# A change to a kernel

A Trainium2 kernel in raw Bass. Each change is traced through the code before it is run; then its result is given, and at the end why.

## The inputs

From the reference program:

~~~python
D_MODEL = 1024
BATCH = 1
SEQ = 256
DEPTH = 2
CHUNK = 64
N_EVEN = (DEPTH + 1) // 2
N_ODD = DEPTH // 2
EPS = 1e-6
NEG_INF = -1e30
HEAD_DIM = 64
A_HEADS = 8
A_KV_HEADS = 2
A_GROUP = A_HEADS // A_KV_HEADS
A_WINDOW = 128
A_WIN_CHUNKS = A_WINDOW // CHUNK
B_HEADS = 8
B_LEFT_CHUNKS = 8
B_MAX_REL = 256
A_Q_W = A_HEADS * HEAD_DIM
A_KV_W = A_KV_HEADS * HEAD_DIM
B_W = B_HEADS * HEAD_DIM
IN_W = A_Q_W + 2 * A_KV_W + 3 * B_W
IN_SPLITS = [A_Q_W, A_Q_W + A_KV_W, A_Q_W + 2 * A_KV_W, A_Q_W + 2 * A_KV_W + B_W, A_Q_W + 2 * A_KV_W + 2 * B_W]
MIX_W = A_Q_W + B_W
C_HEADS = 16
C_Q_LORA = 384
C_KV_LORA = 256
C_NOPE = 64
C_ROPE = 32
C_QK = C_NOPE + C_ROPE
C_V = 64
ROPE_THETA = 10000.0
Q_BLOCK = 128
D_FF = 2816
N_EXPERTS = 8
TOP_K = 2
EXPERT_FF = 3584
kernel_name = "hybrid_chunk_causal_swa_u2_mla_moe"
~~~

The reference program's inputs, by name, type and shape:

~~~text
x: float32 [1, 256, 1024]
ev_attn_norm: float32 [1, 1024]
ev_w_in: float32 [1, 1024, 2304]
ev_a_q_norm: float32 [1, 64]
ev_a_k_norm: float32 [1, 64]
ev_a_sinks: float32 [1, 8]
ev_b_q_norm: float32 [1, 64]
ev_b_k_norm: float32 [1, 64]
ev_b_rel_bias: float32 [1, 8, 513]
ev_w_out: float32 [1, 1024, 1024]
ev_ffn_norm: float32 [1, 1024]
ev_w_gate: float32 [1, 1024, 2816]
ev_w_up: float32 [1, 1024, 2816]
ev_w_down: float32 [1, 2816, 1024]
od_attn_norm: float32 [1, 1024]
od_w_dq: float32 [1, 1024, 384]
od_q_a_norm: float32 [1, 384]
od_w_uq: float32 [1, 384, 1536]
od_w_dkv: float32 [1, 1024, 288]
od_kv_a_norm: float32 [1, 256]
od_w_ukv: float32 [1, 256, 2048]
od_q_norm: float32 [1, 96]
od_k_norm: float32 [1, 96]
od_w_o: float32 [1, 1024, 1024]
od_ffn_norm: float32 [1, 1024]
od_router: float32 [1, 1024, 8]
od_e_gate: float32 [1, 8, 1024, 3584]
od_e_up: float32 [1, 8, 1024, 3584]
od_e_down: float32 [1, 8, 3584, 1024]
~~~

## The kernel

This version passes the check below. Parts that the changes do not touch are left out, as marked.

~~~python
from contextlib import ExitStack
import numpy as np
import concourse.bass as bass
from concourse import mybir
ALU = mybir.AluOpType
ACT = mybir.ActivationFunctionType
AX = mybir.AxisListType
F32 = mybir.dt.float32
F32R = mybir.dt.float32r
I32 = mybir.dt.int32
U32 = mybir.dt.uint32
P = 128
D = 1024
KD = D // P
SEQ = 256
TB = SEQ // P
CHUNK = 64
# ... lines 18 to 23 left out
C_HEADS, C_NOPE, C_ROPE, C_V = 16, 64, 32, 64
C_QK = C_NOPE + C_ROPE
# ... lines 26 to 32 left out
NW = 512
# ... lines 34 to 44 left out
CHUNKS = (2, 2, 2, 1)
# ... lines 46 to 49 left out
G_FWD = {0: 0, 1: KD, 2: 2 * KD, 3: 3 * KD}
# ... lines 51 to 55 left out
def gain_rows(inputs):
# ... lines 57 to 63 left out
    for row, name in ((G_CQ, "od_q_norm"), (G_CK, "od_k_norm")):
        g[row, 0:C_NOPE] = inputs[name][0, 0:C_NOPE]
    return g
def constants():
# ... lines 68 to 71 left out
    for b, at, keys in ((0, 0, P), (1, P, 2 * P)):
        q = (b * P + np.arange(P))[:, None]
        k = np.arange(keys)[None, :]
        qc, kc = q // CHUNK, k // CHUNK
        c[:, C_DIST + at:C_DIST + at + keys] = np.where((kc <= qc) & (kc >= qc - 1), -np.abs(q - k), NEG)
        c[:, C_MASK + at:C_MASK + at + keys] = np.where(kc <= qc, 0.0, NEG)
# ... lines 78 to 86 left out
def plan(w):
    pieces, quarters = [], []
    def add(stage, src, nk, n, place, kind="", c=0):
        per = 2 if n <= NW else 1
        first = len(quarters)
        for k in range(0, nk, per):
            quarters.append((len(pieces), k, min(per, nk - k)))
        pieces.append(dict(stage=stage, src=src, nk=nk, n=n, place=place, kind=kind, c=c, per=per,
                           q0=first, q1=len(quarters)))
# ... lines 96 to 113 left out
    small += [("uq", cols(w["w_uq"], j * NW, NW), Q_LORA // P, NW) for j in range(3)]
# ... lines 115 to 119 left out
    return pieces, quarters
# ... lines 121 to 132 left out
def trunk(nc, a, out):
# ... lines 134 to 137 left out
    pieces, quarters = plan(weights)
# ... lines 139 to 144 left out
    for p in pieces:
        p["turn"] = uses[p["place"]]
        uses[p["place"]] += 1
    stage_pieces = lambda s: [n for n, p in enumerate(pieces) if p["stage"] == s]
    with ExitStack() as ctx:
# ... lines 150 to 169 left out
        gq = sb("gq", [P, C_QK])
        gk = sb("gk", [P, C_QK])
        sinks = sb("sinks", [P, A_HEADS])
        eps = sb("eps", [P, 1])
        ss = sb("ss", [P, 68])
        rt = sb("rt", [P, 68])
        rinv = sb("rinv", [P, 68])
        nmax = sb("nmax", [P, 2, 4])
        mx = sb("mx", [P, 2, 2])
        esum = sb("esum", [P, 2, 4])
        den = sb("den", [P, 2, 2])
        kr = sb("kr", [P, TB, C_ROPE])
        ident = cst[:, C_ID:C_ID + P]
        NORM = 66
        scratch = ring[:, 5:7, :].rearrange("p a b -> p (a b)")
        proj = scratch[:, 0:TB * IN_W].rearrange("p (t n) -> p t n", t=TB)
        kv = scratch[:, 0:4096].rearrange("p (t n) -> p t n", t=TB)
        qc = scratch[:, 4096:7168].rearrange("p (t n) -> p t n", t=TB)
        kbuf = scratch[:, 7168:7168 + KBUFS * TB * C_QK].rearrange("p (b t n) -> p b t n", b=KBUFS, t=TB)
        hf = h[:, :, :].rearrange("p t n -> p (t n)")
        gsf = gs[:, :, :].rearrange("p t n -> p (t n)")
        acf = act_t[:, :, :].rearrange("p t n -> p (t n)")
        qkT = hf[:, 0:1024].rearrange("p (b n) -> p b n", b=2)
        sc = [hf[:, 1024:1024 + LANES], hf[:, 1024 + LANES:1024 + 2 * LANES], acf[:, 0:LANES]]
        pn = gsf[:, 0:2 * LANES].rearrange("p (b n) -> p b n", b=2)
        pT = y[:, 0:2 * LANES].rearrange("p (b n) -> p b n", b=2)
        turned_k = acf[:, 0:TB * C_ROPE].rearrange("p (t n) -> p t n", t=TB)
        turned_q = acf.rearrange("p (t h n) -> p t h n", t=TB, h=C_HEADS)
        rope_q, rope_k = (y[:, c:c + 2 * TB * C_ROPE].rearrange("p (t n) -> p t n", t=TB)
                          for c in (TB * Q_LORA, TB * Q_LORA + 2 * TB * C_ROPE))
        bias0 = scratch[:, 4608:4608 + B_HEADS * P].rearrange("p (h n) -> p h n", h=B_HEADS)
        bias1 = scratch[:, 5632:5632 + 2 * B_HEADS * P].rearrange("p (h n) -> p h n", h=B_HEADS)
        lat = y[:, 0:TB * Q_LORA].rearrange("p (t n) -> p t n", t=TB)
        lkv = gsf[:, 0:TB * (KV_LORA + C_ROPE)].rearrange("p (t n) -> p t n", t=TB)
        bank = [ctx.enter_context(nc.psum_tensor(f"bank{i}", [P, NW], F32)) for i in range(8)]
        arrived = [sem(f"arrived{i}") for i in range(RING)]
        first_arrived = [sem(f"first_arrived{j}") for j in range(4)]
        hi_ready = sem("hi_ready")
        lo_ready = sem("lo_ready")
        quarter_used = sem("quarter_used")
        x_loaded = [sem("x_loaded_0"), sem("x_loaded_1")]
        consts_loaded = sem("consts_loaded")
        tables_loaded = sem("tables_loaded")
        rows_loaded = sem("rows_loaded")
        gains_loaded = sem("gains_loaded")
        ones_set = sem("ones_set")
        eps_set = sem("eps_set")
        gains_turned = sem("gains_turned")
        gain_cols_ready = sem("gain_cols_ready")
# ... lines 219 to 227 left out
        copied_dve = sem("copied_dve")
        x_added = sem("x_added")
        squared = sem("squared")
        head_ss = sem("head_ss")
        head_sqrt = sem("head_sqrt")
        head_rinv = sem("head_rinv")
        queries_ready = sem("queries_ready")
# ... lines 235 to 241 left out
        qk_turned = sem("qk_turned")
# ... lines 243 to 262 left out
        lin = []
        na = nd = 0
        for s in ("in", "out", "dq", "dkv", "uq", "ukv", "o"):
            for j, n in enumerate(stage_pieces(s)):
                add = s in ("out", "o")
                na, nd = na + (not add), nd + (not add)
                lin.append(dict(stage=s, piece=n, j=j, n=pieces[n]["n"], add=add, na=na, nd=nd))
        dest = {"in": lambda t, j, n: proj[:, t, j * NW:j * NW + n], "dq": lambda t, j, n: lat[:, t, :],
                "dkv": lambda t, j, n: lkv[:, t, :], "uq": lambda t, j, n: qc[:, t, j * NW:j * NW + n],
                "ukv": lambda t, j, n: kv[:, t, j * NW:j * NW + n]}
        stage_lin = lambda s: [(i, c) for i, c in enumerate(lin) if c["stage"] == s]
        def sources(g):
# ... lines 275 to 285 left out
            return (lambda t: qc[:, t, c * C_QK:(c + 1) * C_QK],
                    lambda t: kbuf[:, g % KBUFS, t, :],
                    lambda t: kv[:, t, c * 128 + C_NOPE:(c + 1) * 128], C_QK)
# ... lines 289 to 348 left out
        FACTOR = {"in": (NORM, rinv_ready, 1), "dq": (NORM, rinv_ready, 3), "dkv": (NORM, rinv_ready, 3),
                  "uq": (2, lat_rinv, 1), "ukv": (64, lat_rinv, 2)}
# ... lines 351 to 353 left out
        def _(sp):
            sp.dma_start(cst[:, 0:C_DIST], const[:, 0:C_DIST]).then_inc(consts_loaded, 16)
            for half in range(2):
# ... lines 357 to 359 left out
                for j in (2 * half, 2 * half + 1):
                    sp.dma_start(ring[:, 0, j * QUARTER:(j + 1) * QUARTER].rearrange("p (k n) -> p k n", k=2),
                                 pieces[0]["src"][:, 2 * j:2 * j + 2, :]).then_inc(first_arrived[j], 16)
            for n, p in enumerate(pieces):
# ... lines 364 to 366 left out
                before = [m for m in range(n) if pieces[m]["place"] == p["place"]]
                if before:
                    sp.wait_ge(lo_ready, pieces[before[-1]]["q1"])
                if p["stage"] == "ffn" and p["place"] >= 5 and all(pieces[m]["stage"] != "ffn" for m in before):
# ... lines 371 to 373 left out
            def load(e, i, kind, c, part):
                at = sum(CHUNKS[:c]) * NW
                rows = D // CHUNKS[c]
                if kind == "down":
                    src = a["od_e_down"][0, bass.ds(e, 1), at + part * NW:at + (part + 1) * NW, :].rearrange(
                        "o (k p) n -> p (o k) n", p=P)
                else:
                    src = a["od_e_" + kind][0, bass.ds(e, 1), part * rows:(part + 1) * rows,
                                            at:at + CHUNKS[c] * NW].rearrange("o (k p) n -> p (o k) n", p=P)
                dst = ring[:, i % RING, :].rearrange("p (k n) -> p k n", k=src.shape[1])
                sp.dma_start(dst, src).then_inc(arrived[i % RING], 16)
            for i, (kind, c, part) in enumerate(order):
                if i < RING:
                    before = [m for m in range(len(pieces)) if pieces[m]["place"] == i]
                    sp.wait_ge(lo_ready, pieces[before[-1]]["q1"])
# ... lines 389 to 414 left out
        def experts_pe(pe, three, turn_norm):
# ... lines 416 to 450 left out
            def quarter(s, q):
# ... lines 452 to 454 left out
                for m in range(2):
                    wh, wl = (at[place_of(q)][:, 4 * m:4 * m + 4, :] for at in (e_hi_at, e_lo_at))
# ... lines 457 to 504 left out
        def _(pe):
            normed = {stage_pieces(s)[0]: n for n, s in enumerate(("in", "ffn", "dq"))}
# ... lines 507 to 510 left out
            def product(q, dst, s_hi, s_lo):
                n, k0, kn = quarters[q]
                p = pieces[n]
# ... lines 514 to 516 left out
                for k in range(k0, k0 + kn):
                    for t in range(TB):
                        for o in range(0, p["n"], NW):
                            m = min(NW, p["n"] - o)
                            at = (k - k0) * p["n"] + o
                            mm = three(dst(t, o // NW)[:, 0:m], s_hi(k, t), s_lo(k, t),
                                       w_hi[:, q % SPLITS, at:at + m], w_lo[:, q % SPLITS, at:at + m],
# ... lines 524 to 526 left out
            def flags(p, k):
                if p["kind"] != "down":
                    return k == 0, k == p["nk"] - 1
                lastc = max(x["c"] for x in pieces if x["kind"] == "down")
# ... lines 531 to 533 left out
            def turn_norm(n):
                for b in range(4):
# ... lines 536 to 539 left out
                    for kk in range(2):
                        for t in range(TB):
                            k = 2 * b + kk
                            at = kk * SEQ + t * P
                            mm = pe.transpose(bank[b][:, at:at + P], xres[:, t, k * P:(k + 1) * P], ident)
                    mm.then_inc(hT_turned, 1)
            def projection(stage, s_hi, s_lo):
                for i, c in stage_lin(stage):
                    if i >= 2:
                        prev = lin[i - 2]
                        pe.wait_ge(copied_act, prev["na"])
                        pe.wait_ge(copied_dve, prev["nd"])
                    p = pieces[c["piece"]]
                    for q in range(p["q0"], p["q1"]):
                        product(q, lambda t, half: bank[4 + 2 * (i % 2) + t], s_hi, s_lo)
            def attention(g0, g1):
                for i in range(g0, g1 + 5):
                    if i < g1:
# ... lines 558 to 566 left out
                    if g0 <= j < g1:
# ... lines 568 to 577 left out
                    if g0 <= j < g1:
# ... lines 579 to 584 left out
                    if g0 <= j < g1:
# ... lines 586 to 593 left out
            def ffn():
                chunks = max(pieces[n]["c"] for n in stage_pieces("ffn")) + 1
                width = [min(NW, D_FF - c * NW) for c in range(chunks)]
                def turn(c):
                    pe.wait_ge(hidden_ready, c + 1)
                    for b in range(width[c] // P):
                        for t in range(TB):
                            at = (b % 2) * SEQ + t * P
                            mm = pe.transpose(bank[2 * (c % 2) + b // 2][:, at:at + P],
                                              act_t[:, t, b * P:(b + 1) * P], ident)
                    mm.then_inc(hidden_turned, 1)
                for n in stage_pieces("ffn"):
                    p = pieces[n]
# ... lines 607 to 616 left out
                    for q in range(p["q0"], p["q1"]):
# ... lines 618 to 628 left out
            pe.wait_ge(queries_ready, 1)
            attention(0, HEADS0)
            pe.wait_ge(o_lo, HEADS0)
            projection("out", sT(hT_hi), sT(hT_lo))
            turn_norm(1)
            ffn()
            turn_norm(2)
            projection("dq", sT(hT_hi), sT(hT_lo))
            projection("dkv", sT(hT_hi), sT(hT_lo))
            pe.wait_ge(copied_act, lin[stage_lin("dkv")[-1][0]]["na"])
            pe.wait_ge(copied_dve, lin[stage_lin("dkv")[-1][0]]["nd"])
            for k in range(5):
                for t in range(TB):
                    src = lat[:, t, k * P:(k + 1) * P] if k < 3 else lkv[:, t, (k - 3) * P:(k - 2) * P]
                    mm = pe.transpose(bank[k // 2][:, (k % 2) * SEQ + t * P:(k % 2) * SEQ + (t + 1) * P],
                                      src, ident)
            mm.then_inc(lat_turned, 1)
            pe.wait_ge(lat_lo, 5)
# ... lines 647 to 653 stand in the diff
            experts_pe(pe, three, turn_norm)
        def eights(ap):
            return ap.rearrange("p (a n) -> p a n", a=8)
        def experts_act(act, norm):
            act.wait_ge(gain_row_loaded, 32)
            act.activation(aT_hi[:, 0, 0:KD * N_EXP], router, ACT.Copy)\
               .then_inc(e_once, 1)
            norm(3)
            act.activation(rt[:, 0:1], eps[:, 0:1], ACT.Exp)
            act.wait_ge(h_ready, 1)
            act.dma_start(h_rows.rearrange("(t p) d -> p t d", p=P), h[:, :, :]).then_inc(h_stored, 16)
            act.wait_ge(mask_ready, 1)
            act.activation(route[:, 13, 0:TB], route[:, 12, 0:TB], ACT.Exp).then_inc(e_once, 1)
            act.wait_ge(route_ready, 1)
            over = act.value_load(ids[0:1, 3:4], min_val=0, max_val=OVER)
            slots = over + N_EXP
            act.wait_ge(idx_ready, 1)
            act.activation(gate_cur, gate_next, ACT.Copy).then_inc(gate_taken, 1)
# ... lines 672 to 677 left out
            act.activation(rt[:, 1:2], eps[:, 0:1], ACT.Silu)
# ... lines 679 to 686 left out
            with act.Fori(0, slots) as s:
# ... lines 688 to 700 left out
                for i, (kind, c, part) in enumerate(order):
# ... lines 702 to 706 left out
                    if kind == "gate" and whole:
# ... lines 708 to 710 left out
                        for m in range(CHUNKS[c]):
                            o = act.activation(gsf[:, m * NW:(m + 1) * NW], bank[m][:, :], ACT.Silu)
# ... lines 713 to 720 left out
                for half in range(2):
                    o = act.activation(ye[:, half * NW:(half + 1) * NW], bank[4 + half][:, :], ACT.Copy,
                                       scale=gate_cur)
# ... lines 724 to 728 left out
        def _(act):
# ... lines 730 to 735 left out
            def split_to(q1):
                while split[0] < min(q1, NQ):
                    q = split[0]
                    n, k0, kn = quarters[q]
                    p = pieces[n]
                    if n == 0:
                        act.wait_ge(first_arrived[q], 16)
                    elif k0 == 0:
                        act.wait_ge(arrived[p["place"]], 16 * (p["turn"] + 1))
                    if q >= SPLITS:
                        act.wait_ge(quarter_used, q - SPLITS + 1)
                    m = kn * p["n"]
                    at = k0 * p["n"]
                    act.activation(w_hi[:, q % SPLITS, 0:m], ring[:, p["place"], at:at + m], ACT.Copy)\
                       .then_inc(hi_ready, 1)
                    split[0] += 1
            def load_rows():
# ... lines 753 to 757 left out
                act.dma_start(gq[:, :], a["od_q_norm"].to_broadcast([P, C_QK])).then_inc(rows_loaded, 16)
                act.dma_start(gk[:, :], a["od_k_norm"].to_broadcast([P, C_QK])).then_inc(rows_loaded, 16)
            def norm(n):
                if n == 0:
                    act.dma_start(g_rows[:, :], a["gains"]).then_inc(gains_loaded, 16)
                    act.wait_ge(eps_set, 1)
                    act.activation(rt[:, 0:1], eps[:, 0:1], ACT.Sqrt)
                    split_to(1)
                    act.wait_ge(gain_cols_ready, 1)
                for k in range(KD):
                    if n == 0 and k % 2 == 0 and k:
                        split_to(k // 2 + 1)
                    if k % 2 == 0:
                        act.wait_ge(hT_turned, 4 * n + k // 2 + 1)
                    act.activation(hT_hi[:, k, :], bank[k // 2][:, (k % 2) * SEQ:(k % 2 + 1) * SEQ], ACT.Copy,
                                   scale=g_cols[:, G_FWD[n] + k:G_FWD[n] + k + 1]).then_inc(hT_hi_ready, 1)
# ... lines 774 to 780 left out
                for t in range(TB):
                    sq = act.activation(h[:, t, :], xres[:, t, :], ACT.Square, accum_out=ss[:, NORM + t:NORM + t + 1])
                link(sq)
                act.activation(rt[:, NORM:NORM + TB], ss[:, NORM:NORM + TB], ACT.Sqrt, bias=eps[:, 0:1],
                               scale=1.0 / D).then_inc(norm_sqrt, 1)
            def projection(stage, then=None):
                for i, c in stage_lin(stage):
                    p = pieces[c["piece"]]
                    for q in range(p["q0"], p["q1"]):
                        split_to(q + LEAD)
                    if not c["add"]:
                        act.wait_ge(quarter_used, p["q1"])
                        scale = 1.0
                        if stage in FACTOR:
                            col, ready, n = FACTOR[stage]
                            act.wait_ge(ready, n)
                            scale = rinv[:, col:col + 1]
                        act.activation(dest[stage](0, c["j"], c["n"]), bank[4 + 2 * (i % 2)][:, 0:c["n"]],
                                       ACT.Copy, scale=scale).then_inc(copied_act, 1)
                    if then is not None:
                        then(c["j"], lin[i])
            def attention(g0, g1):
                act.wait_ge(rows_loaded, 48)
                for i in range(g0, g1 + 5):
                    if i < g1:
                        w = sources(i)[3]
                        q_col, k_col = ((G_AQ, G_AK) if i < A_HEADS else (G_BQ, G_BK) if i < HEADS0
                                        else (G_CQ, G_CK))
                        act.wait_ge(qk_turned, i + 1)
                        for at, col in ((0, q_col), (SEQ, k_col)):
# ... lines 811 to 816 stand in the diff
                        b = j % 2
                        act.activation(sc[j % 3][:, 0:P], sc[j % 3][:, 0:P], ACT.Exp, bias=nmax[:, b, 0:1],
                                       accum_out=esum[:, b, 0:1])
                        e = act.activation(sc[j % 3][:, P:LANES], sc[j % 3][:, P:LANES], ACT.Exp, bias=nmax[:, b, 1:2],
                                           accum_out=esum[:, b, 1:2])
                        if j < A_HEADS:
                            e = act.activation(esum[:, b, 2:4], nmax[:, b, 0:2], ACT.Exp,
                                               bias=sinks[:, j:j + 1])
                        e.then_inc(exp_ready, 1)
                    j = i - 4
                    if g0 <= j < g1:
                        act.wait_ge(p_turned, j + 1)
                        act.activation(pT[:, j % 2, :], bank[4 + j % 2][:, 0:LANES], ACT.Copy)\
                           .then_inc(pT_ready, 1)
                    j = i - 5
# ... lines 832 to 837 stand in the diff
                    c = p["c"]
                    if p["kind"] == "down" and p["q1"] == pieces[stage_pieces("ffn")[-1]]["q1"]:
                        turned(c)
                    for q in range(p["q0"], p["q1"]):
                        split_to(q + LEAD)
                    if p["kind"] == "gate":
                        act.wait_ge(quarter_used, p["q1"])
                        act.wait_ge(rinv_ready, 2)
                        for t in range(TB):
                            s = act.activation(gs[:, t, 0:p["n"]], bank[gate_bank(c) + t][:, 0:p["n"]], ACT.Silu,
                                               scale=rinv[:, NORM + t:NORM + t + 1])
                        s.then_inc(silu_ready, 1)
                    if p["kind"] == "up" and c == 0 or p["kind"] == "down" and c < ffn_chunks - 2:
                        turned(c if p["kind"] == "up" else c + 1)
            ffn_chunks = (D_FF + NW - 1) // NW
            def turned(c):
                act.wait_ge(hidden_turned, c + 1)
                for m in range(min(NW, D_FF - c * NW) // (2 * P)):
                    o = act.activation(aT_hi[:, 2 * m:2 * m + 2, :].rearrange("p a n -> p (a n)"),
# ... lines 857 to 859 left out
            def in_squares(j, chunk):
                if j in (1, 3):
                    act.wait_ge(copied_act, chunk["na"])
                    act.wait_ge(copied_dve, chunk["nd"])
                if j == 1:
                    for t in range(TB):
                        act.activation(hf[:, 640 * t:640 * t + 640], proj[:, t, 0:A_V], ACT.Square)\
                           .then_inc(squared, 1)
                if j == 2:
                    act.wait_ge(head_ss, 1)
                    act.activation(rt[:, 0:20], ss[:, 0:20], ACT.Sqrt, bias=eps[:, 0:1], scale=1.0 / HD)\
                       .then_inc(head_sqrt, 1)
                if j == 3:
                    for t in range(TB):
                        act.activation(hf[:, 1024 * t:1024 * t + 1024], proj[:, t, B_Q:B_V], ACT.Square)\
                           .then_inc(squared, 1)
                if j == 4:
                    act.wait_ge(head_ss, 2)
                    act.activation(rt[:, 20:52], ss[:, 20:52], ACT.Sqrt, bias=eps[:, 0:1], scale=1.0 / HD)\
                       .then_inc(head_sqrt, 1)
# ... lines 880 to 888 left out
            for k in range(5):
                col = G_QA + k
                act.activation(aT_hi[:, k, :], bank[k // 2][:, (k % 2) * SEQ:(k % 2 + 1) * SEQ], ACT.Copy,
                               scale=g_cols[:, col:col + 1]).then_inc(lat_hi, 1)
            act.wait_ge(copied_dve, lin[stage_lin("dkv")[-1][0]]["nd"])
            act.wait_ge(copied_act, lin[stage_lin("dkv")[-1][0]]["na"])
            for t in range(TB):
                act.activation(hf[:, 0:Q_LORA], lat[:, t, :], ACT.Square, accum_out=ss[:, 2 + t:3 + t])
                link(act.activation(hf[:, 384:384 + KV_LORA], lkv[:, t, 0:KV_LORA], ACT.Square,
                                    accum_out=ss[:, 4 + t:5 + t]))
                link(act.activation(hf[:, 0:C_ROPE], lkv[:, t, KV_LORA:], ACT.Square,
                                    accum_out=ss[:, 64 + t:65 + t]))
            act.activation(rt[:, 2:4], ss[:, 2:4], ACT.Sqrt, bias=eps[:, 0:1], scale=1.0 / Q_LORA)
            act.activation(rt[:, 4:6], ss[:, 4:6], ACT.Sqrt, bias=eps[:, 0:1], scale=1.0 / KV_LORA)\
               .then_inc(lat_ss, 1)
            projection("uq")
            act.wait_ge(lat_rinv, 2)
            first_ukv = pieces[stage_pieces("ukv")[0]]["q0"]
            split_to(first_ukv + 3)
            act.wait_ge(copied_dve, lin[stage_lin("uq")[-1][0]]["nd"])
            act.wait_ge(copied_act, lin[stage_lin("uq")[-1][0]]["na"])
            act.activation(hf[:, 0:16 * C_QK], qc[:, 0, :], ACT.Square).then_inc(squared, 1)
            for i, c in stage_lin("ukv"):
                j = c["j"]
                act.wait_ge(quarter_used, first_ukv + j + 1)
                act.activation(kv[:, 0, j * NW:(j + 1) * NW], bank[4 + 2 * (i % 2)][:, :], ACT.Copy,
                               scale=rinv[:, 64:65]).then_inc(copied_act, 1)
                if j == 0:
                    split_to(first_ukv + 4)
                    act.activation(gsf[:, 0:10 * C_QK], qc[:, 1, 0:10 * C_QK], ACT.Square).then_inc(squared, 1)
                    act.activation(y[:, 0:6 * C_QK], qc[:, 1, 10 * C_QK:], ACT.Square).then_inc(squared, 1)
                act.wait_ge(copied_act, c["na"])
                act.wait_ge(copied_dve, c["nd"])
                for t in range(TB):
                    nope = kv[:, t, j * NW:(j + 1) * NW].rearrange("p (h n) -> p h n", h=4)[:, :, 0:C_NOPE]
                    at = 1536 + t * 4 * C_NOPE if j == 0 else (2 * (j - 1) + t) * 4 * C_NOPE
                    if j == 1 and t == 0:
                        act.wait_ge(head_ss, 3)
                    o = act.activation(hf[:, at:at + 4 * C_NOPE].rearrange("p (h n) -> p h n", h=4), nope,
                                       ACT.Square)
                o.then_inc(squared, 1)
                if j == 1:
# ... lines 931 to 939 stand in the diff
        def rope(eng, v, turned, table, link):
            half = C_ROPE // 2
            heads = [P, C_HEADS, half]
            o = None
            for at in (0, half):
                o = eng.tensor_tensor(turned[:, :, at:at + half], v[:, :, half - at:C_ROPE - at],
                                      table[:, C_ROPE + at:C_ROPE + at + half].unsqueeze(1).to_broadcast(heads),
                                      ALU.mult)
            link(o)
            link(eng.tensor_tensor(v, v, table[:, 0:C_ROPE].unsqueeze(1).to_broadcast([P, C_HEADS, C_ROPE]),
                                   ALU.mult))
            return eng.tensor_tensor(v, v, turned, ALU.add)
        def experts_dve(dve, norm, link):
            R = lambda i: route[:, i, :].rearrange("p (t e) -> p t e", e=N_EXP)
            dve.wait_ge(gain_row_loaded, 32)
            dve.wait_ge(e_once, 1)
            dve.tensor_tensor(aT_lo[:, 0, 0:KD * N_EXP], router, aT_hi[:, 0, 0:KD * N_EXP].bitcast(F32), ALU.subtract)
            norm(3)
            for t in range(TB):
                o = dve.scalar_tensor_tensor(h[:, t, :], xres[:, t, :], rinv[:, NORM + t:NORM + t + 1], acf[:, 0:D],
# ... lines 960 to 972 left out
            for n, (src, hot, top) in enumerate(((1, 2, 10), (3, 4, 11))):
                m = route[:, top, 0:TB]
                first = route[:, top, TB:2 * TB]
                link(dve.tensor_reduce(m, R(src), AX.X, ALU.max))
                link(dve.tensor_tensor(R(5), R(src), wide(m), ALU.is_equal))
                link(dve.tensor_tensor(R(5), R(5), R(14), ALU.mult))
                link(dve.tensor_reduce(first, R(5), AX.X, ALU.min))
# ... lines 980 to 1008 left out
            link(dve.tensor_reduce(ids_f[:, 3:4], cnt[:, 1, :], AX.X, ALU.add))
# ... lines 1010 to 1036 left out
            with dve.Fori(0, slots) as s:
# ... lines 1038 to 1042 left out
                def turned(c):
                    dve.wait_ge(e_aT_hi, s * NCH + (c + 1))
                    for part in range(CHUNKS[c]):
                        at = slice(part * NW, (part + 1) * NW)
                        o = dve.tensor_tensor(eT_lo[:, at], bank[6 + part][:, :], eT_hi[:, at].bitcast(F32),
                                              ALU.subtract)
                    o.then_inc(e_aT_lo, 1)
                for i, (kind, c, part) in enumerate(order):
# ... lines 1051 to 1055 left out
                    if kind == "up" and whole:
                        dve.wait_ge(quarter_used, s * EQ + (NQ + 4 * (i + 1)))
                        dve.wait_ge(e_silu, s * NCH + (c + 1))
                        for m in range(CHUNKS[c]):
                            at = slice(m * NW, (m + 1) * NW)
                            o = dve.tensor_tensor(y[:, at], gsf[:, at], bank[2 + m][:, :], ALU.mult)
# ... lines 1062 to 1080 left out
        def _(dve):
# ... lines 1082 to 1091 left out
            def split_to(q1):
                while split[0] < min(q1, NQ):
                    q = split[0]
                    n, k0, kn = quarters[q]
                    p = pieces[n]
                    m = kn * p["n"]
                    at = k0 * p["n"]
                    dve.wait_ge(hi_ready, q + 1)
                    dve.tensor_tensor(w_lo[:, q % SPLITS, 0:m], ring[:, p["place"], at:at + m],
                                      w_hi[:, q % SPLITS, 0:m].bitcast(F32), ALU.subtract).then_inc(lo_ready, 1)
                    split[0] += 1
            def norm(n):
                if n == 0:
# ... lines 1105 to 1110 left out
                    split_to(1)
                for k in range(KD):
                    if n == 0 and k % 2 == 0 and k:
                        split_to(k // 2 + 1)
# ... lines 1115 to 1119 left out
                dve.reciprocal(rinv[:, NORM:NORM + TB], rt[:, NORM:NORM + TB]).then_inc(rinv_ready, 1)
                dve.wait_ge(rinv_ready, n + 1)
            def projection(stage, then=None):
                for i, c in stage_lin(stage):
                    p = pieces[c["piece"]]
                    for q in range(p["q0"], p["q1"]):
                        split_to(q + LEAD)
                    dve.wait_ge(quarter_used, p["q1"])
                    if not c["add"]:
# ... lines 1129 to 1134 left out
                        o.then_inc(copied_dve, 1)
# ... lines 1136 to 1141 left out
            def attention(g0, g1):
                dve.wait_ge(rows_loaded, 48)
                dve.wait_ge(tables_loaded, 16)
                for i in range(g0, g1 + 5):
                    n, j = i - 3, i - 1
                    norm_, score = g0 <= n < g1, g0 <= j < g1
# ... lines 1148 to 1178 left out
                    if score:
                        dve.wait_ge(dve_step, biased)
                        dve.tensor_reduce(mj[:, 0:1], sj[:, 0:P], AX.X, ALU.max)
                    if norm_:
                        dve.wait_ge(dve_step, inverted)
                        if n >= 2:
                            dve.wait_ge(p_turned, n - 1)
                        dve.tensor_scalar(pn[:, n % 2, 0:P], sn[:, 0:P], den[:, n % 2, 0:1], None, ALU.mult)
                    if score:
                        most = mark(dve.tensor_reduce(mj[:, 1:2], sj[:, P:LANES], AX.X, ALU.max))
                    if norm_:
                        dve.tensor_scalar(pn[:, n % 2, P:LANES], sn[:, P:LANES], den[:, n % 2, 1:2], None, ALU.mult)\
                           .then_inc(p_ready, 1)
                    if score:
                        dve.wait_ge(dve_step, most)
                        if j < A_HEADS:
                            dve.tensor_scalar(nmax[:, j % 2, 0:2], mj, sinks[:, j:j + 1], -1.0, ALU.max, ALU.mult)\
                               .then_inc(max_ready, 1)
                        else:
                            dve.tensor_scalar(nmax[:, j % 2, 0:2], mj, -1.0, None, ALU.mult).then_inc(max_ready, 1)
                    j = i - 5
                    if g0 <= j < g1:
# ... lines 1201 to 1206 stand in the diff
                for m in range(min(NW, D_FF - c * NW) // (2 * P)):
                    two = lambda b: b[:, 2 * m:2 * m + 2, :].rearrange("p a n -> p (a n)")
                    o = dve.tensor_tensor(two(aT_lo), bank[2 * (c % 2) + m][:, :], two(aT_hi).bitcast(F32),
                                          ALU.subtract)
                o.then_inc(aT_lo_ready, 1)
            def ffn():
                for n in stage_pieces("ffn"):
                    p = pieces[n]
                    c = p["c"]
                    if p["kind"] == "down" and n == stage_pieces("ffn")[-1]:
                        turned(c)
                    for q in range(p["q0"], p["q1"]):
                        split_to(q + LEAD)
                    if p["kind"] == "up":
                        dve.wait_ge(quarter_used, p["q1"])
                        dve.wait_ge(silu_ready, c + 1)
                        for t in range(TB):
                            o = dve.scalar_tensor_tensor(act_t[:, t, 0:p["n"]], bank[2 - 2 * (c % 2) + t][:, 0:p["n"]],
# ... lines 1225 to 1234 left out
            dve.memset(eps[:, :], EPS).then_inc(eps_set, 1)
# ... lines 1236 to 1240 left out
            def in_sums(j):
                if j == 1:
                    for t in range(TB):
                        dve.wait_ge(squared, t + 1)
                        o = dve.tensor_reduce(ss[:, 10 * t:10 * t + 10],
                                              hf[:, 640 * t:640 * t + 640].rearrange("p (h n) -> p h n", n=HD),
                                              AX.X, ALU.add)
                    o.then_inc(head_ss, 1)
                if j == 2:
                    dve.wait_ge(head_sqrt, 1)
                    link(dve.reciprocal(rinv[:, 0:20], rt[:, 0:20]))
# ... lines 1252 to 1255 left out
                    o.then_inc(queries_ready, 1)
                if j == 3:
                    for t in range(TB):
                        dve.wait_ge(squared, TB + t + 1)
                        o = dve.tensor_reduce(ss[:, 20 + 16 * t:36 + 16 * t],
                                              hf[:, 1024 * t:1024 * t + 1024].rearrange("p (h n) -> p h n", n=HD),
                                              AX.X, ALU.add)
                    o.then_inc(head_ss, 1)
                if j == 4:
                    dve.wait_ge(head_sqrt, 2)
                    dve.reciprocal(rinv[:, 20:52], rt[:, 20:52]).then_inc(head_rinv, 1)
# ... lines 1267 to 1275 left out
                dve.wait_ge(lat_hi, min(5, 2 * (k // 2) + 2))
                col = G_QA + k
                dve.scalar_tensor_tensor(aT_lo[:, k, :], bank[k // 2][:, (k % 2) * SEQ:(k % 2 + 1) * SEQ],
                                         g_cols[:, col:col + 1], aT_hi[:, k, :].bitcast(F32), ALU.mult,
                                         ALU.subtract).then_inc(lat_lo, 1)
            dve.wait_ge(lat_ss, 1)
            dve.reciprocal(rinv[:, 2:4], rt[:, 2:4]).then_inc(lat_rinv, 1)
            dve.reciprocal(rinv[:, 64:66], rt[:, 4:6]).then_inc(lat_rinv, 1)
            dve.wait_ge(lat_rinv, 2)
            src = lkv[:, :, KV_LORA:]
            half = C_ROPE // 2
            dve.wait_ge(ropes_set, 1)
            for at in (0, half):
                dve.tensor_tensor(turned_k[:, :, at:at + half], src[:, :, half - at:C_ROPE - at],
                                  rope_k[:, :, C_ROPE + at:C_ROPE + at + half], ALU.mult)
            link(dve.tensor_tensor(kr[:, :, :], src, rope_k[:, :, 0:C_ROPE], ALU.mult))
            link(dve.tensor_tensor(kr[:, :, :], kr[:, :, :], turned_k, ALU.add))
            projection("uq")
            first_ukv = pieces[stage_pieces("ukv")[0]]["q0"]
            split_to(first_ukv + 3)
            def key_sum(j):
                for t in range(TB):
                    at = 1536 + t * 4 * C_NOPE if j == 0 else (2 * (j - 1) + t) * 4 * C_NOPE
                    col = 32 + 4 * t if j == 0 else 40 + 12 * t + 4 * (j - 1)
                    o = dve.tensor_reduce(ss[:, col:col + 4],
                                          hf[:, at:at + 4 * C_NOPE].rearrange("p (h n) -> p h n", n=C_NOPE),
                                          AX.X, ALU.add)
                return o
            def key_value_out(j):
                i, c = stage_lin("ukv")[j]
# ... lines 1306 to 1318 stand in the diff
               .then_inc(head_ss, 1)
            key_value_out(1)
            dve.wait_ge(squared, 7)
            dve.tensor_reduce(ss[:, 16:26], gsf[:, 0:10 * C_QK].rearrange("p (h n) -> p h n", n=C_QK), AX.X, ALU.add)
            dve.tensor_reduce(ss[:, 26:32], y[:, 0:6 * C_QK].rearrange("p (h n) -> p h n", n=C_QK), AX.X, ALU.add)
            dve.wait_ge(squared, 8)
            link(key_sum(0))
            for t in range(TB):
                o = dve.tensor_scalar(ss[:, 32 + 4 * t:36 + 4 * t], ss[:, 32 + 4 * t:36 + 4 * t], ss[:, 64 + t:65 + t],
                                      None, ALU.add)
            o.then_inc(head_ss, 1)
            key_value_out(2)
# ... lines 1331 to 1337 stand in the diff
            for j in range(1, 4):
                dve.wait_ge(squared, 8 + j)
                o = key_sum(j)
            link(o)
            for t in range(TB):
                o = dve.tensor_scalar(ss[:, 40 + 12 * t:52 + 12 * t], ss[:, 40 + 12 * t:52 + 12 * t],
                                      ss[:, 64 + t:65 + t], None, ALU.add)
            o.then_inc(head_ss, 1)
            dve.wait_ge(head_sqrt, 4)
            dve.reciprocal(rinv[:, 40:64], rt[:, 40:64]).then_inc(head_rinv, 1)
            attention(HEADS0, HEADS)
            projection("o")
            experts_dve(dve, norm, link)
        @block.gpsimd
        def _(pool):
            step = [0]
            def link(ins):
                step[0] += 1
                ins.then_inc(pool_step, 1)
# ... lines 1357 to 1367 left out
            for table, gains in ((rope_q, gq), (rope_k, gk)):
                for at, of in ((0, 0), (half, half), (C_ROPE, half), (C_ROPE + half, 0)):
                    g = gains[:, C_NOPE + of:C_NOPE + of + half].unsqueeze(1).to_broadcast([P, TB, half])
                    o = pool.tensor_tensor(table[:, :, at:at + half], cos_sin[:, :, at:at + half], g, ALU.mult)
# ... lines 1372 to 1374 left out
            o.then_inc(ropes_set, 1)
            pool.wait_ge(head_rinv, 1)
            for t in range(TB):
                v = proj[:, t, B_K:B_V].rearrange("p (h n) -> p h n", n=HD)
                r = rinv[:, 28 + 16 * t:36 + 16 * t]
                o = pool.tensor_tensor(v, v, r.unsqueeze(2).to_broadcast([P, B_HEADS, HD]), ALU.mult)
            o.then_inc(normed_pool, 1)
            def row_sum(dst, src, tmp):
                link(pool.tensor_tensor(tmp[:, :, 0:4], src[:, :, 0:4], src[:, :, 4:8], ALU.add))
                link(pool.tensor_tensor(tmp[:, :, 4:6], tmp[:, :, 0:2], tmp[:, :, 2:4], ALU.add))
                return pool.tensor_tensor(dst.unsqueeze(2), tmp[:, :, 4:5], tmp[:, :, 5:6], ALU.add)
            def make_k(c):
                if c >= KBUFS:
                    pool.wait_ge(qk_turned, HEADS0 + c - KBUFS + 1)
                b = (HEADS0 + c) % KBUFS
                for t in range(TB):
                    col = 32 + 4 * t + c if c < 4 else 40 + 12 * t + c - 4
                    r = rinv[:, col:col + 1]
                    pool.tensor_scalar(kbuf[:, b, t, 0:C_NOPE], kv[:, t, c * 128:c * 128 + C_NOPE], r, None,
# ... lines 1394 to 1399 stand in the diff
                    pool.wait_ge(head_rinv, 3)
                make_k(c)
            pool.wait_ge(pv_done, HEADS)
            pool.dma_start(acf[:, 0:D], a["od_ffn_norm"].to_broadcast([P, D])).then_inc(gain_row_loaded, 16)
            pool.dma_start(router.rearrange("p (k e) -> p k e", e=N_EXP),
                           a["od_router"][0].rearrange("(k p) e -> p k e", p=P)).then_inc(gain_row_loaded, 16)
            def gather():
                pool.indirect_dma_start(he, None, h_rows, bass.IndirectOffsetOnAxis(ap=idx_next, axis=0))\
                    .then_inc(gathered, 16)
            link(pool.memset(zero_u, 0))
            pool.wait_ge(h_stored, 16)
            pool.wait_ge(idx_ready, 1)
            gather()
            pool.tensor_copy(idx_cur, idx_next).then_inc(idx_taken, 1)
            R = lambda i: route[:, i, :].rearrange("p (t e) -> p t e", e=N_EXP)
            pool.wait_ge(route_ready, 1)
            link(pool.memset(cnt[:, 2, :], 0.0))
            for e in range(1, N_EXP):
                link(pool.tensor_tensor(cnt[:, 2, e:e + 1], cnt[:, 2, e - 1:e], cnt[:, 1, e - 1:e], ALU.add))
# ... lines 1419 to 1464 left out
~~~

## The check

Each version is built for the chip and then run in the instruction-level simulator with its race detector on. The run must end, and the outputs must be finite and agree with the reference within bounds. A version can fail by a data race, a semaphore race, a deadlock, NaN or inf, wrong values, a read of memory that it has not written, or a refusal by the build. The simulator fills memory that was never written with NaN and refuses most reads of bytes that still belong to an earlier tile.

## Change 1, to the kernel above

~~~diff
--- before.py
+++ after.py
@@ -647,7 +647,7 @@
             projection("uq", sT(aT_hi), sT(aT_lo))
             projection("ukv", lambda k, t: aT_hi[:, 3 + k, t * P:(t + 1) * P],
                        lambda k, t: aT_lo[:, 3 + k, t * P:(t + 1) * P])
-            pe.wait_ge(queries_ready, 2)
+            pe.wait_ge(queries_ready, 3)
             attention(HEADS0, HEADS)
             pe.wait_ge(o_lo, HEADS)
             projection("o", sT(hT_hi), sT(hT_lo))
@@ -811,6 +811,10 @@
                             o = act.activation(qkT[0:w, i % 2, at:at + SEQ], bank[i % 2][0:w, at:at + SEQ],
                                                ACT.Copy, scale=g_cols[0:w, col:col + 1])
                         o.then_inc(qkT_ready, 1)
+                    if g0 and i == g0 + 1:
+                        act.wait_ge(head_ss, 5)
+                        act.activation(rt[:, 40:64], ss[:, 40:64], ACT.Sqrt, bias=eps[:, 0:1], scale=1.0 / C_QK)\
+                           .then_inc(head_sqrt, 1)
                     j = i - 2
                     if g0 <= j < g1:
                         act.wait_ge(max_ready, j + 1)
@@ -832,6 +836,8 @@
                     if g0 <= j < g1:
                         act.wait_ge(pv_done, j + 1)
                         act.activation(o_place(hT_hi, j), o_psum(j), ACT.Copy).then_inc(o_hi, 1)
+                    if g0 and i > g1:
+                        split_to(pieces[stage_pieces("o")[0]]["q0"] + i - g1)
             def ffn():
                 for n in stage_pieces("ffn"):
                     p = pieces[n]
@@ -931,9 +937,6 @@
                     act.wait_ge(head_ss, 4)
                     act.activation(rt[:, 0:40], ss[:, 0:40], ACT.Sqrt, bias=eps[:, 0:1], scale=1.0 / C_QK)\
                        .then_inc(head_sqrt, 1)
-            act.wait_ge(head_ss, 5)
-            act.activation(rt[:, 40:64], ss[:, 40:64], ACT.Sqrt, bias=eps[:, 0:1], scale=1.0 / C_QK)\
-               .then_inc(head_sqrt, 1)
             attention(HEADS0, HEADS)
             projection("o")
             experts_act(act, norm)
@@ -1201,6 +1204,8 @@
                         dve.wait_ge(o_hi, j + 1)
                         dve.tensor_tensor(o_place(hT_lo, j), o_psum(j), o_place(hT_hi, j).bitcast(F32),
                                           ALU.subtract).then_inc(o_lo, 1)
+                    if g0 and i > g1:
+                        split_to(pieces[stage_pieces("o")[0]]["q0"] + i - g1)
             ffn_chunks = (D_FF + NW - 1) // NW
             def turned(c):
                 dve.wait_ge(aT_hi_ready, c + 1)
@@ -1306,13 +1311,10 @@
                 dve.wait_ge(quarter_used, first_ukv + j + 1)
                 dve.tensor_scalar(kv[:, 1, j * NW:(j + 1) * NW], bank[5 + 2 * (i % 2)][:, :], rinv[:, 65:66], None,
                                   ALU.mult).then_inc(copied_dve, 1)
-            def turn_queries(t):
-                dve.wait_ge(squared, 5 + 2 * t)
-                v = qc[:, t, :].rearrange("p (h n) -> p h n", n=C_QK)[:, :, C_NOPE:]
-                return rope(dve, v, turned_q[:, t], rope_q[:, t, :], link)
             dve.wait_ge(squared, 5)
             dve.wait_ge(copied_act, lin[stage_lin("uq")[-1][0]]["na"])
-            turn_queries(0)
+            v = qc[:, 0, :].rearrange("p (h n) -> p h n", n=C_QK)[:, :, C_NOPE:]
+            rope(dve, v, turned_q[:, 0], rope_q[:, 0, :], link).then_inc(queries_ready, 1)
             key_value_out(0)
             split_to(first_ukv + 4)
             dve.tensor_reduce(ss[:, 0:16], hf[:, 0:1536].rearrange("p (h n) -> p h n", n=C_QK), AX.X, ALU.add)\
@@ -1331,7 +1333,6 @@
             dve.wait_ge(head_sqrt, 3)
             dve.reciprocal(rinv[:, 32:40], rt[:, 32:40]).then_inc(head_rinv, 1)
             dve.reciprocal(rinv[:, 0:32], rt[:, 0:32]).then_inc(dve_rinv, 1)
-            turn_queries(1).then_inc(queries_ready, 1)
             dve.wait_ge(dve_rinv, 1)
             dve.tensor_scalar(rinv[:, 0:32], rinv[:, 0:32], C_QK ** -0.5, None, ALU.mult)
             key_value_out(3)
@@ -1394,6 +1395,10 @@
                                        ALU.mult)
                     o = pool.tensor_scalar(kbuf[:, b, t, C_NOPE:], kr[:, t, :], r, None, ALU.mult)
                 o.then_inc(k_ready, 1)
+            pool.wait_ge(squared, 7)
+            pool.wait_ge(copied_dve, lin[stage_lin("uq")[-1][0]]["nd"])
+            v = qc[:, 1, :].rearrange("p (h n) -> p h n", n=C_QK)[:, :, C_NOPE:]
+            rope(pool, v, turned_q[:, 1], rope_q[:, 1, :], link).then_inc(queries_ready, 1)
             pool.wait_ge(head_rinv, 2)
             for c in range(C_HEADS):
                 if c == 4:
~~~

### Trace

1. Hunks in order.
 - PE: the wait before attention(HEADS0, HEADS) rises from queries_ready 2 to 3.
 - ACT attention: Sqrt of ss[:, 40:64] into rt[:, 40:64] (wait head_ss 5, increment head_sqrt) now sits at i == g0 + 1, after the qkT copies.
 - ACT attention tail: split_to(q0 of "o" + i - g1) for i > g1. It touches w_hi, ring and hi_ready.
 - ACT before attention: the old head_ss 5 wait and Sqrt are removed.
 - DVE attention tail: the same split_to, touching w_lo and lo_ready.
 - DVE: turn_queries is removed. The t=0 rope stays inline and increments queries_ready.
 - DVE: turn_queries(1) is removed.
 - Pool: waits squared 7 and the uq copied_dve count, ropes qc[:, 1] through turned_q[:, 1], and increments queries_ready.

2. queries_ready. Can one engine's increment stand in for the other's at the wait for 3? The in stage gives 1 (`o.then_inc(queries_ready, 1)` at j == 2). DVE t=0 gives one and Pool t=1 gives one, so the total is 3. The wait needs every increment, so it cannot pass early. The first wait, for 1, precedes PE's in-stage attention. Both new increments depend on later uq work, which PE produces after that wait. The count holds.

3. Pool rope inputs. Squares: the in stage makes 4, qc[:, 0] makes 5, and the gsf and y squares of qc[:, 1] make 6 and 7. All come from ACT, whose queue is strict FIFO, so squared 7 means ACT has finished reading qc[:, 1]. DVE writes qc[:, 1] in the uq projection, and the copied_dve wait covers that. rope_q is y[:, 768:896]. The ACT square writes y[:, 0:576] and pT is y[:, 0:768], so neither touches it. Pool wrote the table itself. Is its own read ordered? DVE waits ropes_set 1 before projection("uq"), and Pool waits for the copied_dve of that projection, so the order exists transitively, also across Q7 cores.

4. Pool rope scratch. acf has TB*NW = 1024 columns. turned_q[:, 0] is columns 0:512 (DVE) and turned_q[:, 1] is columns 512:1024 (Pool), so they are disjoint. sc[2] is acf[:, 0:384], first used in attention, behind queries_ready 3. Inside rope the two multiplies into turned precede link(o), then v is multiplied and linked, then added. DVE's sums of the qc[:, 1] squares read gsf and y, not qc. All operands are in SBUF, which Pool may use. Pool's wait for squared 7 needs only ACT, PE and the ukv j=0 step, none of which needs make_k. Nothing fails here.

5. Deadlock through the later Sqrt. DVE stops at `dve.wait_ge(head_sqrt, 4)` until ACT reaches the block at i = 17. ACT gets there after qk_turned 17 and 18. The keys for c=0 and c=1 need head_rinv 2, which DVE gives earlier. Pool needs head_rinv 3 only at c == 4. Head_ss 5 comes from DVE before its stop. On printed lines this chain has no cycle. PE's own attention waits are partly left out.

6. Removed wait. What else did ACT's head_ss 5 wait order besides ss[:, 40:64]? DVE issues head_ss 5 after the loop `for j in range(1, 4): dve.wait_ge(squared, 8 + j); o = key_sum(j)`. key_sum reads hf[:, at:at + 256] with at = (2*(j-1)+t)*256:
 - j=1: t=0 reads 0:256, t=1 reads 256:512.
 - j=2: 512:1024.
 - j=3: 1024:1536.
The old wait therefore also held ACT until those reads of hf were done.

7. ACT's first writes in attention. qkT is hf[:, 0:1024] viewed as two rows of 512. At i = 16, ACT waits qk_turned 17 and runs `act.activation(qkT[0:w, i % 2, at:at + SEQ], ...)` at 0 and 256, which is hf[0:96, 0:512]. At i = 17 it writes hf[0:96, 512:1024]. The moved head_ss 5 wait stands after both. So the first copy hits what key_sum(1) reads, and the second hits what key_sum(2) reads.

8. Does another chain order these? Before i = 16 ACT waits rows_loaded 48, long met, and qk_turned 17. PE reaches that transpose after queries_ready 3, which needs DVE's t=0 rope (before key_value_out(0)) and Pool's rope. The head's key comes from Pool's make_k(0), after head_rinv 2. DVE gives that at `dve.reciprocal(rinv[:, 32:40], ...)`, ahead of key_value_out(3) and of all three late key_sums. Neither source carries the completion of key_sum(1). A hidden PE wait on the last copied_dve would only reach key_value_out(3), still ahead of the sums. The only increment after the sums and before DVE's stop is head_ss 5, and ACT is its printed consumer, now too late.

9. Could lag hide it? key_sum(3) also needs squared 11, which ACT emits just before entering attention, so DVE may well be inside these reductions as ACT copies. The Trainium skill's architecture overview says engines run in parallel and synchronise only through semaphores, and that unsynchronised access to the same memory is a real hazard. An order by timing is no order to a race detector.

10. Remaining places. The split_to calls run at i = 33 to 36 and target q0+1 to q0+4, on both ACT and DVE. ACT's slot reuse stays behind `quarter_used, q - SPLITS + 1`, and DVE's stays behind hi_ready. SPLITS is left out, but PE has consumed all quarters below q0 by then. The new Sqrt writes rt[:, 40:64] after head_ss 5, and ss[:, 40:64] is finished by then.

11. Weighing. The Pool rope and the queries_ready count close. The moved head_ss 5 wait leaves ACT's write of hf[0:96, 0:512] unordered against DVE's key_sum(1) read, and the next head's write unordered against key_sum(2). This missing edge exists on every schedule and comes before any damaged value could reach the output. The forecast is a data race on hf.

Verdict before the run: it fails with a data race (chance of passing: 4 in 100).

### Result

The version failed with a data race.

~~~text
RaceCondition: Single-core race (core 0)
WRITE(h) without proper synchronization with prior op READ(h) which is DVE instruction #371, but this WRITE is only synchronized with DVE instructions through #370.
Prior Instruction I-5779 : DVE TensorReduce wait:S[squared]>=9 out=[dt.float32@ss_set+40:[[68, 128], [1, 4]]] in=[dt.float32@h_set:[[2048, 128], [64, 4], [1, 64]]] op=AluOpType.add axis=AxisListType.X 
Current Instruction I-4373 : ACT Activation wait:S[qk_turned]>=17 out=[dt.float32@h_set:[[2048, 96], [1, 256]]] in=[dt.float32@bank0_set:[[512, 96], [1, 256]], 0, dt.float32@g_cols_set+41:[[43, 96], [1, 1]], 0] func=ActivationFunctionType.Copy 
~~~

## Trying a fix

Steps 6 to 8 found it: #371 is the DVE `key_sum(1)` read of `hf` at t = 0, known to follow `squared` 9, and the ACT write is the i = 16 `qkT` copy after `qk_turned` 17. The wait for `head_ss` 5 must precede both early copies.

~~~diff
--- before.py
+++ after.py
@@ -813,5 +813,4 @@
                         o.then_inc(qkT_ready, 1)
                     if g0 and i == g0 + 1:
-                        act.wait_ge(head_ss, 5)
                         act.activation(rt[:, 40:64], ss[:, 40:64], ACT.Sqrt, bias=eps[:, 0:1], scale=1.0 / C_QK)\
                            .then_inc(head_sqrt, 1)
@@ -938,4 +937,5 @@
                     act.activation(rt[:, 0:40], ss[:, 0:40], ACT.Sqrt, bias=eps[:, 0:1], scale=1.0 / C_QK)\
                        .then_inc(head_sqrt, 1)
+            act.wait_ge(head_ss, 5)
             attention(HEADS0, HEADS)
             projection("o")
~~~

DVE posts `head_ss` 5 after all late key sums, so ACT now writes `qkT` behind their reads, and the later Sqrt stays covered. DVE needs only `squared` 11 and work before attention to get there, so the wait closes no cycle. Two risks remain: left-out PE waits could tie `qk_turned` 18 to the stopped DVE, and the Pool rope or the early splits could hold a race that the first message hid. Chance of passing: 85 in 100.

The patched version passed the check.

The run confirms that the wait before `attention(HEADS0, HEADS)` removes the race and brings no deadlock; it was not run on a chip, and no hunk was tested alone. It cures the fault but gives up the overlap of the first copies with the late key sums. "must precede both early copies" is too strong: separate increments after `key_sum(1)` and `key_sum(2)`, awaited before their respective copies, would order them too. The forecast's PE risk concerned left-out lines.

## Why change 1 failed

The deciding rule, from the Trainium skill's architecture overview, is that engines run in parallel and only semaphores order them. Before the change, the wait ahead of `attention(HEADS0, HEADS)` held ACT until DVE had finished every key sum. With that wait moved behind the copies, a chip could sum overwritten squares and scale keys wrongly (not run).

The trace in hindsight. The trace's forecast of a data race on `hf` was right. Steps 6 to 8 decided it. The message confirms the i = 16 pair; the overlap of i = 17 with `key_sum(2)` follows from the code but is not named.

Step 8 is false in "The only increment after the sums and before DVE's stop is head_ss 5": `link(o)` stands between the sums and that stop too. DVE's `link` is not printed, and no printed ACT line waits on it, so the finding stands. Step 8 also reasoned about a hidden PE wait; the message shows that no such wait ordered the pair.

Step 4 is false in "Pool's wait for squared 7 needs only ACT, PE and the ukv j=0 step": DVE is needed too. Before those squares ACT waits for `lat_rinv` 2 and for the `copied_dve` count of the uq projection, and both come from DVE. DVE reaches them without `make_k`, so the finding stands.

Step 5 rested partly on left-out PE waits. The patched version ran to its end with the Sqrt still at `i == g0 + 1`, so those waits closed no cycle there.

To carry over. When a semaphore wait moves later, list every earlier read and write on the other engine that it also covered, and compare their ranges with each access that now precedes the wait, including accesses through other views of the same tensor. Where two overlap and at least one is a write, another chain of semaphores must order them.
